# A change to a kernel

A Trainium2 kernel in raw Bass. Each change is traced through the code before it is run; then its result is given, and at the end why.

## The inputs

From the reference program:

~~~python
D_MODEL = 1024
BATCH = 1
SEQ = 512
DEPTH = 2
N_MIXERS = 2
PLE_DIM = 256
ATT_HEADS = 16
ATT_HEAD_DIM = 64
ATT_WIDTH = ATT_HEADS * ATT_HEAD_DIM
QUERY_BLOCK = 128
REC_HEADS = 8
REC_KEY_DIM = 128
REC_VAL_DIM = 128
REC_WIDTH = REC_HEADS * REC_KEY_DIM
REC_VWIDTH = REC_HEADS * REC_VAL_DIM
CHUNK = 64
N_ATT_LAYERS = (DEPTH + 1) // 2
N_REC_LAYERS = DEPTH // 2
EPS = 1e-6
DEPTH_2 = 1
HEAD_DIM = 64
N_HEADS_A = 8
N_HEADS_B = 8
WIDTH_A = N_HEADS_A * HEAD_DIM
WIDTH_B = N_HEADS_B * HEAD_DIM
ROPE_DIM = HEAD_DIM // 4
ROPE_THETA = 500000.0
IDX_HEADS = 8
IDX_DIM = 64
TOPK_MAX = 256
BLOCK_Q = 128
D_FF = 4 * D_MODEL
IN_SPLITS = (WIDTH_A, WIDTH_A, WIDTH_A,
             WIDTH_B, WIDTH_B, WIDTH_B,
             IDX_HEADS * IDX_DIM, IDX_DIM,
             IDX_HEADS,
             D_MODEL, D_MODEL)
IN_COLS = sum(IN_SPLITS)
_drawn_inputs = setup_inputs
def setup_inputs(seed=0):
    out = dict(first_inputs(seed))
    for name, value in second_inputs(seed + 1).items():
        if name != "x":
            out[name + "_2"] = value
    return out
def setup_inputs(seed=0):
    import zlib
    import numpy as np
    out = dict(_drawn_inputs(seed))
    spreads = {}
    factors = {'b_ada_2': 4.807, 'g_post_mix_2': 3.677, 'g_pre_ffn_2': 3.712, 'g_post_ffn_2': 3.82}
    for name, (base, spread) in spreads.items():
        noise = np.random.default_rng([zlib.crc32(name.encode()), seed]).standard_normal(out[name].shape)
        drawn = base * np.exp(spread * noise) if base else spread * noise
        out[name] = __import__('jax').numpy.asarray(drawn.astype(out[name].dtype))
    for name, factor in factors.items():
        out[name] = (out[name] * factor).astype(out[name].dtype)
    return out
~~~

## The kernel

This version passes the check below. Parts that the changes do not touch are left out, as marked.

~~~python
from contextlib import ExitStack
import numpy as np
import concourse.bass as bass
from concourse import mybir
P = 128
T = 512
TT = T // P
D = 1024
KT = D // P
G = 512
HD = 64
NEG = -3.0e38
# ... lines 13 to 15 left out
STK_UNIT = [(0, 0), (1, 0), (2, 0), (2, 256)]
STK_COLS = [512, 384, 384]
GATE_A = [3, 7, 0, 4, 1, 5, 2, 6]
# ... lines 19 to 25 stand in the diff
ALU = mybir.AluOpType
# ... lines 27 to 40 stand in the diff
for _name, *_use in STAGES:
# ... lines 42 to 47 stand in the diff
    def mark(self, ins):
        self.n += 1
# ... lines 50 to 52 left out
    def after(self, ins):
        self.mark(ins)
        self.wait()
def build(nc, a):
    ctx = ExitStack()
    with ctx:
        def sb(name, shape, dt=F32):
            return ctx.enter_context(nc.sbuf_tensor(name, shape, dt))
# ... lines 61 to 64 left out
        d_at = nc.sbuf_base
        slot["D"] = sb("slot_D", [P, 4096])
        feat = {x: slot[x][:, :].rearrange("p (k t) -> p k t", k=KT) for x in "ABCD"}
        tok = {x: slot[x][:, :].rearrange("p (t d) -> p t d", t=TT) for x in "ABCD"}
        xh, xl = sb("xh", [P, KT, T], F32R), sb("xl", [P, KT, T], F32R)
        y_at = nc.sbuf_base
        yh = sb("yh", [P, KT, T], F32R)
        yl_at = nc.sbuf_base
        yl = sb("yl", [P, KT, T], F32R)
        wk = nc.alloc_sbuf_tensor_at("work_hi", [P, KT, T], F32, offset=y_at)
        wl = nc.alloc_sbuf_tensor_at("work_lo", [P, KT, T], F32, offset=yl_at)
# ... lines 76 to 81 left out
        ev = sb("ev", [P, 4, T])
        grow = sb("gain_row", [P, D])
        mask = sb("causal_mask", [P, T])
        ident = sb("ident", [P, P])
# ... lines 86 to 88 left out
        lbc = sb("lb_cols", [P, 6, KT])
        stat = sb("stat", [P, 64])
# ... lines 91 to 96 stand in the diff
        rope = [slot["D"][:, 2048:2560], slot["D"][:, 2560:3072]]
        rope_t = slot["D"][:, 3200:3264].rearrange("p (a t f) -> p a t f", a=2, t=TT)
# ... lines 99 to 105 stand in the diff
        stk_sp = [[feat["A"][:, 3 * e + u, :] for u in range(3)] for e in range(2)]
        stk_at = [[feat["A"][:, 6, :], feat["A"][:, 7, :], slot["C"][:, 0:G]],
                  [slot["C"][:, j * D:j * D + G] for j in (1, 2, 3)]]
        isc = slot["A"][:, 2048:3328]
# ... lines 110 to 112 left out
            return wk[:, 6 + tile, :] if tile < 2 else feat["A"][:, tile - 2, :]
        r_f2 = wk[:, 0:4, :].rearrange("p a (b c) -> p (a b) c", b=2)
        r_tree = wl[:, 0:4, :].rearrange("p a (b c) -> p (a b) c", b=2)
# ... lines 116 to 128 stand in the diff
        bank_full, bank_free = sem("bank_full"), sem("bank_free")
        ev_free, hi_done = sem("ev_free"), sem("hi_done")
# ... lines 131 to 133 left out
        S = {}
        def sg(name):
            if name not in S:
                S[name] = sem(name)
            return S[name]
# ... lines 139 to 235 left out
        def _(pe):
# ... lines 237 to 267 left out
            def groups(name, count, kinds, skip=0, **kw):
                n0, c0 = BASE[name][0] + 4 * skip, BASE[name][1] + 2 * skip
                for g in range(count):
                    group(n0 + 4 * g, c0 + 2 * g, kinds, **kw)
            def transposes(name, src, ready, tiles=KT, skip=0):
                n0 = BASE[name][0]
                pe.wait_ge(*ready)
                for k in range(tiles):
                    n = n0 + k
                    pe.wait_ge(bank_free, n + 1)
                    for t in range(TT):
                        tr = pe.transpose(bank(n)[:, t * P:t * P + P], src[:, t, k * P:k * P + P], ident[:, :])
                    tr.then_inc(bank_full, 1)
            def split_of(name):
                return ev_free, BASE[name][2] + 4
            def beside(x, tile, k):
                c = BASE[x][1] + tile // 2
                cut = slice(tile % 2 * P, tile % 2 * P + P)
                if k == 0:
                    pe.wait_ge(sg(x + "_free"), tile + 1)
                    pe.wait_ge(w_ready, c + 3)
                w_h, w_l = beside_h[c % 2][:, k, cut], beside_l[c % 2][:, k, cut]
                pe.matmul(ps[:, 7, :], w_h, xh[:, k, :], start=k == 0, stop=False)
                pe.matmul(ps[:, 7, :], w_h, xl[:, k, :], start=False, stop=False)
                mm = pe.matmul(ps[:, 7, :], w_l, xh[:, k, :], start=False, stop=k == 7)
                if k == 7:
                    mm.then_inc(sg(x + "_full"), 1)
                    if tile % 2:
# ... lines 296 to 347 stand in the diff
                    mm = pe.matmul(ps[:, 7, 4 * n + c:4 * n + c + 1], ada_acc[n][:, c * P:c * P + P],
                                   one[:, :], start=True, stop=True)
            mm.then_inc(sg("ada_sum"), 1)
            pe.wait_ge(sg("fl_split"), 1)
            for t in range(TT):
                for k in range(KT):
# ... lines 354 to 356 left out
                    mm = pe.matmul(ps[:, 0, 16 * t:16 * t + 16], xl[:, k, cut], wsm_h[:, k, 0:16], start=False, stop=k == KT - 1)
            mm.then_inc(sg("fl_full"), 1)
            pe.wait_ge(sg("fl_rows"), 1)
# ... lines 360 to 370 stand in the diff
                pe.wait_ge(ev_free, BASE[f"pt{l}"][2] + 6)
                for n in range(2):
# ... lines 373 to 380 left out
            pe.sem_inc(sg("rec_full"), 2)
            pe.wait_ge(sg("f_ready"), KT)
# ... lines 383 to 441 left out
            for t in range(TT):
                for k in range(KT):
# ... lines 444 to 447 left out
                    mm = pe.matmul(o, xl[:, k, cut], wsm_h[:, k, :], start=False, stop=k == KT - 1)
            mm.then_inc(sg("ki_full"), 1)
            pe.wait_ge(sg("ki_rows"), 1)
            for t in range(TT):
                mm = pe.transpose(ps[:, 1, t * P:t * P + P], ev[:, 1, t * P:t * P + P], ident[:, :])
            mm.then_inc(sg("ki_turned"), 1)
            pe.wait_ge(sg("ki_ready"), 1)
            for q in range(TT):
                kw = (q + 1) * P
                for hh in range(8):
                    b = 8 * q + hh
                    hs = slice(HD * (hh % 2), HD * (hh % 2) + HD)
# ... lines 460 to 462 left out
                              start=True, stop=True).then_inc(sg("idx_full"), 1)
            pe.wait_ge(sg("idx_relu"), 32)
# ... lines 465 to 475 stand in the diff
            pe.wait_ge(sg("tri_in"), 16)
            for i in range(4):
# ... lines 478 to 499 stand in the diff
                                           stk_sp[e][u][:, o:o + (TT - j2) * P], start=False, stop=j2 == TT - 1)
                        if j < 3:
                            mm.then_inc(sg("stk_r"), 1)
                for unit in range(11, 16):
# ... lines 504 to 518 stand in the diff
            for g in range(4):
                group(n0 + 4 * g, c0 + g, True, act_h=yh, act_l=yl, a0=4 * (g % 2), chunks=1)
            groups("out2", 2, False, ready=(sg("merged"), 0))
            def rows_of(name, col):
                n0 = BASE[name][0]
                for b in range(2):
                    pe.wait_ge(bank_free, n0 + b + 1)
                    for k in range(4):
                        c = modc[:, col + 4 * b + k:col + 4 * b + k + 1]
                        mm = pe.matmul(bank(n0 + b)[:, k * P:k * P + P], c.broadcast_to([P, P]), ident[:, :],
                                       start=True, stop=True)
                    mm.then_inc(bank_full, 1)
# ... lines 531 to 545 left out
        def _(act):
# ... lines 547 to 557 left out
            def high_after(name, d=0):
                high(BASE[name][1] + d + 2)
# ... lines 560 to 572 left out
            def turned_with_gain(name, gains, bias=None, tiles=KT):
                n0, _, u0, _ = BASE[name]
                for k in range(tiles):
                    if gains is None:
                        empty_to_ev(n0 + k, u0 + k)
                    else:
                        empty_to_ev(n0 + k, u0 + k, ACT.Identity, scale=gains[:, k:k + 1],
                                    bias=0.0 if bias is None else bias[:, k:k + 1])
# ... lines 581 to 583 left out
            def empty_groups(name, count, dst, skip=0, **kw):
                for g in range(count):
                    high_after(name, skip // 2 + 2 * g)
                    empty_all(name, 4, lambda m: dst(4 * g + m), skip=skip + 4 * g, **kw)
                    high_after(name, skip // 2 + 2 * g + 1)
            def gated(name, gate, **gain):
                n0, _, u0, _ = BASE[name]
                for m in range(8):
                    act.activation(gate(m), gate(m), ACT.Silu).then_inc(sg(name + "_silu"), 1)
                    empty_to_ev(n0 + m, u0 + m, **gain)
            def token_dst(x, g=0):
                return lambda m: tok[x][:, m % 4, (m // 4 + g) * G:(m // 4 + g) * G + G]
            def emptied_with_squares(l, n0):
                for t in range(TT):
# ... lines 598 to 603 stand in the diff
                turned_with_gain(f"pt{l}", None, tiles=2)
                high_after(f"outb{l}")
# ... lines 606 to 621 left out
                square(f"norm{l + 1}", 3, h, tok["B"], sg(f"pg{l}_h"), 8)
                root(f"norm{l + 1}")
# ... lines 624 to 651 stand in the diff
            high(1)
            act.wait_ge(const_in, 16 * CONSTS)
            act.activation(stat[:, 40:48], stat[:, 32:40], ACT.Silu).then_inc(sg("c_silu"), 1)
            root("norm0")
            turned_with_gain("norm0", gcol[:, 0, :])
# ... lines 657 to 663 stand in the diff
            A.n += 1
# ... lines 665 to 672 stand in the diff
            turned_with_gain("norm1", gcol[:, 1, :])
            empty_groups("qfi1", 2, lambda m: feat["A"][:, m, :])
# ... lines 675 to 681 left out
            act.sem_inc(sg("g1_free"), 1)
            act.wait_ge(sg("f_ready"), KT)
            act.dma_start(ev[:, 0:2, :], a["c_levels"].rearrange("p (a s) -> p a s", a=2)).then_inc(sg("level_in"), 16)
            for i in range(4):
# ... lines 686 to 688 left out
                for e in range(2):
                    act.wait_ge(sg("kd_turned"), 2 * i + (e + 1))
                    act.activation(r_kt[e], ps[:, 3 + e, 0:384], ACT.Copy).then_inc(sg("kd_copied"), 1)
# ... lines 692 to 732 left out
            empty_groups("b2", 1, lambda m: feat["D"][:, m, :], scale=HD ** -0.5)
            empty_groups("b2", 1, lambda m: feat["D"][:, 4 + m, :], skip=4)
# ... lines 735 to 766 stand in the diff
            for g in range(4):
                for m in range(4):
# ... lines 769 to 777 left out
            empty_groups("out2", 1, token_dst("B"))
# ... lines 779 to 810 left out
        def _(dve):
# ... lines 812 to 822 left out
            def split_all(name, dst, tiles=KT, first=0):
                n0, _, u0, s0 = BASE[name]
                for k in range(tiles):
                    split(n0 + k, u0 + k, s0 + k, dst, first + k)
# ... lines 827 to 834 left out
                    dve.tensor_scalar(tok["D"][:, t, :], h[:, t, :], stat[:, 12 + t:13 + t], None, ALU.mult)\
                       .then_inc(sg(name + "_xn"), 1)
            def post(l, last=None):
# ... lines 838 to 841 left out
                    V.after(dve.tensor_tensor(grow[:, :], grow[:, :], slot["C"][:, 0:D], ALU.mult))
                for t in range(TT):
# ... lines 844 to 846 left out
                    dve.tensor_tensor(h[:, t, :], h[:, t, :], y, ALU.add).then_inc(last or sg(f"post{l}"), 1)
            def gated(name, gate):
                n0, _, u0, s0 = BASE[name]
                for m in range(8):
                    dve.wait_ge(sg(name + "_silu"), m + 1)
                    dve.wait_ge(bank_free, n0 + m + 9)
                    e = ev[:, (u0 + m) % 4, :]
                    V.after(dve.tensor_tensor(e, e, gate(m), ALU.mult))
                    split_tile(e, s0 + m, Y, m).then_inc(ev_free, 1)
            def out_and_ple(l):
# ... lines 857 to 861 left out
                for m in range(8):
                    n, t = divmod(m, 4)
                    dve.wait_ge(bank_free, n0 + m + 9)
                    e = ev[:, (u0 + m) % 4, :]
                    hh = h[:, t, n * G:n * G + G]
                    V.after(dve.tensor_tensor(e, e, tok["A"][:, t, n * G:n * G + G], ALU.mult))
# ... lines 868 to 901 stand in the diff
                for n in range(12):
                    acc = ada_acc[n]
                    for c in (2 * n, 2 * n + 1):
# ... lines 905 to 912 left out
                        dve.sem_inc(sg("ada_used"), 1)
                    dve.sem_inc(sg("ada_acc"), 1)
                dve.wait_ge(sg("ada_sum"), 1)
                V.after(dve.tensor_tensor(modc[:, :], modc[:, :], ps[:, 7, 0:48], ALU.add))
                for g, c in ((2, 8), (3, 32)):
                    dve.scalar_tensor_tensor(out=gcol[:, g, :], in0=modc[:, c:c + 8], scalar=1.0, in1=gcol[:, g, :],
                                             op0=ALU.add, op1=ALU.mult).then_inc(sg("gains2"), 1)
# ... lines 920 to 922 left out
            dve.tensor_tensor(lbc[:, 4, :], lbc[:, 1, :], lbc[:, 2, :], ALU.subtract).then_inc(sg("lb_sub"), 1)
# ... lines 924 to 929 left out
            dve.sem_inc(sg("fl_split"), 1)
# ... lines 931 to 936 left out
            dve.sem_inc(sg("fl_rows"), 1)
            dve.wait_ge(sg("fl_turned"), 1)
            C5, C6, C7 = (feat["D"][:, k, :] for k in (5, 6, 7))
# ... lines 940 to 943 left out
            dve.sem_inc(sg("fl_x"), 1)
            dve.wait_ge(sg("fl_ln"), 1)
            V.after(dve.tensor_scalar(C7, C7, 0.0, None, ALU.min))
            V.after(dve.tensor_tensor(C7, C7, C5, ALU.subtract))
# ... lines 948 to 960 stand in the diff
            V.after(dve.reciprocal(lbc[:, 1, :], lbc[:, 0, :]))
# ... lines 962 to 971 left out
            for m in range(8):
                dve.wait_ge(bank_free, n0 + 8 + m + 9)
                e = ev[:, (u0 + m) % 4, :]
                V.mark(dve.tensor_scalar(feat["B"][:, m, :], e, lbc[:, 0, m:m + 1], lbc[:, 1, m:m + 1], ALU.mult, ALU.add))
                V.after(dve.tensor_scalar(feat["C"][:, m, :], e, lbc[:, 5, m:m + 1], lbc[:, 0, m:m + 1], ALU.mult, ALU.add))
                dve.sem_inc(ev_free, 1)
# ... lines 978 to 993 left out
                        V.after(dve.tensor_tensor(q_[e], q_[e], feat["B"][:, 2 * i + e, :], ALU.mult))
# ... lines 995 to 1084 left out
            for q in range(TT):
                kw = (q + 1) * P
                strip = isc[:, KOFF[q]:KOFF[q] + kw]
                for hh in range(8):
# ... lines 1089 to 1094 left out
                    dve.sem_inc(sg("idx_acc"), 1)
# ... lines 1096 to 1098 left out
            for q in range(1, TT):
                kw = (q + 1) * P
                strip, w, e = isc[:, KOFF[q]:KOFF[q] + kw], tw[:, 0:kw], eq[:, 0:kw]
# ... lines 1102 to 1109 left out
                V.after(dve.tensor_scalar(stat[:, 25:26], stat[:, 24:25], -1.0, float(TOPK), ALU.mult, ALU.add))
                V.after(dve.tensor_tensor_scan(strip, e, e, 0.0, ALU.add, ALU.bypass))
# ... lines 1112 to 1120 stand in the diff
                return x.rearrange("p (a c) -> p a c", a=2)[:, :, 0:P] if u == 2 else x[:, 0:P].unsqueeze(1)
            def each(mask_, u):
                return mask_.unsqueeze(1).broadcast_to([P, 2 if u == 2 else 1, P])
# ... lines 1124 to 1148 stand in the diff
            n0, _, u0, s0 = BASE["merge2"]
            for g in range(4):
                for m in range(4):
                    k = 4 * (g // 2) + m
                    dve.wait_ge(bank_free, n0 + 4 * g + m + 9)
                    dve.wait_ge(sg("gates"), KT + (k + 1 if g % 2 else 4 * (g // 2)))
# ... lines 1155 to 1158 left out
                        V.after(dve.tensor_tensor(e, e, feat["D"][:, GATE_B[k], :], ALU.mult))
# ... lines 1160 to 1162 left out
                    dve.sem_inc(ev_free, 1)
# ... lines 1164 to 1193 left out
    sel = np.zeros((P, 16), np.float32)
# ... lines 1195 to 1234 left out
~~~

## The check

Each version is built for the chip and then run in the instruction-level simulator with its race detector on. The run must end, and the outputs must be finite and agree with the reference within bounds. A version can fail by a data race, a semaphore race, a deadlock, NaN or inf, wrong values, a read of memory that it has not written, or a refusal by the build. The simulator fills memory that was never written with NaN and refuses most reads of bytes that still belong to an earlier tile.

## Change 1, to the kernel above

~~~diff
--- before.py
+++ after.py
@@ -19,7 +19,6 @@
 GATE_B = [3, 7, 0, 4, 1, 5, 2, 6]
 TREE = {4: 0, 8: 128, 16: 192, 32: 224, 64: 240, 128: 248}
 KOFF = [0, 128, 384, 768]
-SPREAD = {2: [(), (0,), (1,), (2,), (3,), (4,), (5,), (6, 7)], 4: [(), (0, 1, 2), (3, 4), (5, 6, 7)]}
 F32 = mybir.dt.float32
 F32R = mybir.dt.float32r
 I32 = mybir.dt.int32
@@ -27,14 +26,14 @@
 ACT = mybir.ActivationFunctionType
 AX = mybir.AxisListType
 STAGES = [
-    ("norm0", 8, 0, 8, 8), ("qkv0", 24, 12, 0, 0), ("g0", 0, 4, 0, 0), ("at0", 8, 0, 8, 8),
+    ("norm0", 8, 0, 8, 8), ("qkv0", 24, 12, 0, 0), ("g0", 0, 4, 0, 0),
     ("outa0", 4, 2, 0, 0), ("pt0", 2, 0, 2, 2), ("outb0", 4, 2, 0, 0), ("pj0", 8, 2, 0, 0), ("ht0", 8, 0, 8, 8),
     ("pg0", 8, 4, 8, 0),
     ("norm1", 8, 0, 8, 8), ("qfi1", 24, 12, 8, 0), ("g1", 0, 4, 0, 0), ("at1", 8, 0, 8, 8),
     ("outa1", 4, 2, 0, 0), ("pt1", 2, 0, 2, 2), ("outb1", 4, 2, 0, 0), ("pj1", 8, 2, 0, 0), ("ht1", 8, 0, 8, 8),
     ("pg1", 8, 4, 8, 0),
     ("norm2", 8, 0, 8, 8), ("qi2", 8, 2, 4, 0), ("qka2", 16, 4, 8, 0), ("va2", 4, 2, 0, 0),
-    ("b2", 12, 6, 0, 0), ("ga2", 0, 4, 0, 0), ("at2", 4, 0, 4, 4), ("gb2", 0, 4, 0, 0), ("merge2", 16, 4, 16, 8), ("out2", 8, 4, 0, 0), ("ga2_0", 2, 0, 0, 0),
+    ("b2", 12, 6, 0, 0), ("ga2", 0, 4, 0, 0), ("gb2", 0, 4, 0, 0), ("merge2", 16, 4, 16, 8), ("out2", 8, 4, 0, 0), ("ga2_0", 2, 0, 0, 0),
     ("norm3", 8, 0, 8, 8), ("ffn", 96, 32, 96, 32), ("ga2_1", 2, 0, 0, 0),
 ]
 BASE, _at = {}, [0, 0, 0, 0]
@@ -42,6 +41,8 @@
     BASE[_name] = tuple(_at)
     _at = [a + b for a, b in zip(_at, _use)]
 CHUNKS = _at[1]
+def stk(i, e, u):
+    return 6 * i + 2 * (2 - u) + e + 1
 class Chain:
     def __init__(self, eng, sem):
         self.eng, self.sem, self.n = eng, sem, 0
@@ -91,6 +92,7 @@
         stat2 = sb("stat2", [P, 32])
         bfc = sb("b_f_col", [P, 1])
         sel = sb("head_select", [P, 16])
+        sel_neg = sb("head_select_neg", [P, 16], F32R)
         m8 = sb("max8", [P, 8])
         one = sb("one", [P, 1])
         perm = slot["D"][:, 3072:3200]
@@ -99,7 +101,7 @@
         wsm = slot["D"][:, 0:576].rearrange("p (k n) -> p k n", k=KT)
         wsm_h = nc.alloc_sbuf_tensor_at("w_small_hi", [P, KT, 72], F32R, offset=d_at + 4 * 576)
         wsm_l = nc.alloc_sbuf_tensor_at("w_small_lo", [P, KT, 72], F32R, offset=d_at + 4 * 1152)
-        ada_w = [feat["C"][:, 0:4, :], feat["C"][:, 4:8, :], wl[:, 0:4, :]]
+        ada_w = [wk[:, 0:4, :], wk[:, 4:8, :], wl[:, 0:4, :]]
         ada_acc = [wl[:, j, :] for j in range(4, 8)] + [ev[:, j, :] for j in range(4)] + [feat["D"][:, j, :] for j in range(4, 8)]
         tok_p = slot["C"][:, 0:1024].rearrange("p (t d) -> p t d", t=TT)
         tri, ones, strict, strict_neg = (grow[:, j * P:j * P + P] for j in range(4))
@@ -116,13 +118,12 @@
         r_kt = [wl[:, 4 + e, 0:384] for e in range(2)]
         r_st = [[wl[:, 4 + e, 384:512]] + [wl[:, 6, (2 * e + j) * P:(2 * e + j + 1) * P] for j in range(2)] for e in range(2)]
         r_junk = wl[:, 7, 0:2 * P]
-        bias_q = [nc.alloc_sbuf_tensor_at(f"bias_q{j}", [P, T], F32R, offset=d_at + 2048 * j) for j in range(4)]
         bias_k = nc.alloc_sbuf_tensor_at("bias_k", [P, T], F32R, offset=d_at + 2048 * 4)
-        tok_w = wk[:, :, :].rearrange("p (t a) c -> p t (a c)", t=TT)
-        top_o = wk[:, 4:8, :]
-        a_s, a_p = [wl[:, j, :] for j in (0, 1, 2)], [wl[:, j, :] for j in (3, 4, 5)]
+        fox_s = [[ev[:, e, :], ev[:, 2 + e, :], feat["D"][:, 5 + e, :]] for e in range(2)]
+        fox_p = [[feat["D"][:, 2 * j + e, :] for j in range(2)] for e in range(2)]
+        top_s = [[ev[:, e, :], ev[:, 2 + e, :], wl[:, 4 + e, :]] for e in range(2)]
+        top_p = [[wk[:, 4 + 2 * j + e, :] for j in range(2)] for e in range(2)]
         nmax, esum, rsum = stat[:, 16:24], stat[:, 48:56], stat[:, 56:64]
-        SB, TB, OB = (0, 1, 5), (2, 3), (4, 6)
         ps = ctx.enter_context(nc.psum_tensor("banks", [P, 8, 512], F32))
         w_landed = [sem(f"w_landed{s}") for s in range(2)]
         w_split, w_ready, w_free = sem("w_split"), sem("w_ready"), sem("w_free")
@@ -296,52 +297,55 @@
                         pe.drain().then_inc(w_free, 1)
             def all_banks_free(name):
                 pe.wait_ge(bank_free, BASE[name][0] + 8)
-            def attention(x, pairs, bias, side, tiles, q_of, k_of, v_of):
-                blocks = 8 * pairs
-                for t in range(blocks + 3):
-                    if t < blocks:
-                        hd, q = divmod(t, 4)
-                        hs, kw = slice(HD * (hd % 2), HD * (hd % 2) + HD), (q + 1) * P
-                        if t >= 3:
-                            pe.wait_ge(sg(x + "_max"), t - 2)
-                        mm = pe.matmul(ps[:, SB[t % 3], 0:kw], q_of(hd // 2)[hs, q * P:q * P + P], k_of(hd // 2)[hs, 0:kw],
-                                       start=True, stop=not bias)
+            def attention(x, pairs, bias, side, probs, turned, q_of, k_of, v_of):
+                steps, per = 4 * pairs, pairs // 2
+                units = KT // per
+                for t in range(steps + 3):
+                    if t < steps:
+                        i, q = divmod(t, 4)
+                        kw = (q + 1) * P
+                        banks = [ps[:, 2 * e + t % 2, 0:kw] for e in range(2)]
+                        if t >= 2:
+                            pe.wait_ge(sg(x + "_max"), 2 * (t - 1))
+                        for e in range(2):
+                            hs = slice(HD * e, HD * e + HD)
+                            mm = pe.matmul(banks[e], q_of(i)[hs, q * P:q * P + P], k_of(i)[hs, 0:kw], start=True, stop=not bias)
+                            if not bias:
+                                mm.then_inc(sg(x + "_scores"), 1)
                         if bias:
-                            if q == 0:
-                                pe.wait_ge(sg(x + "_bias"), hd + 1)
-                            mm = pe.matmul(ps[:, SB[t % 3], 0:kw], bias_q[hd % 4][:, q * P:q * P + P],
-                                           bias_k[:, 0:kw], start=False, stop=True)
-                        mm.then_inc(sg(x + "_scores"), 1)
-                    if t < blocks:
-                        steps = 16 // tiles
-                        for k in SPREAD[tiles][t % steps]:
-                            beside(side, t // steps, k)
-                    if 2 <= t < blocks + 2:
+                            for e in range(2):
+                                hs = slice(HD * e, HD * e + HD)
+                                pe.matmul(banks[e], sel_neg[hs, 2 * i + e:2 * i + e + 1].broadcast_to([HD, P]), bias_k[hs, 0:kw],
+                                          start=False, stop=True).then_inc(sg(x + "_scores"), 1)
+                        for k in range(units * (t % per), units * (t % per) + units):
+                            beside(side, t // per, k)
+                    if 2 <= t < steps + 2:
                         b = t - 2
-                        pe.wait_ge(sg(x + "_exp"), b + 1)
-                        if b >= 2:
-                            pe.wait_ge(sg(x + "_evac"), b - 1)
-                        for j in range(b % 4 + 1):
-                            mm = pe.transpose(ps[:, TB[b % 2], j * P:j * P + P], a_s[b % 3][:, j * P:j * P + P],
-                                              ident[:, :])
-                        mm.then_inc(sg(x + "_turned"), 1)
+                        for e in range(2):
+                            pe.wait_ge(sg(x + "_norm"), 2 * b + (e + 1))
+                            if b >= 1:
+                                pe.wait_ge(sg(x + "_evac"), 2 * b + e - 1)
+                            for j in range(b % 4 + 1):
+                                mm = pe.transpose(ps[:, 4 + e, j * P:j * P + P], probs[e][b % 3][:, j * P:j * P + P], ident[:, :])
+                            mm.then_inc(sg(x + "_turned"), 1)
                     if t >= 3:
                         b = t - 3
-                        hd, q = divmod(b, 4)
-                        pe.wait_ge(sg(x + "_evac"), b + 1)
-                        if b >= 2:
-                            pe.wait_ge(sg(x + "_out"), b - 1)
+                        i, q = divmod(b, 4)
+                        if q == 0 and i >= 1:
+                            pe.wait_ge(sg(x + "_out"), i)
+                        pe.wait_ge(sg(x + "_evac"), 2 * b + 2)
                         for j in range(q + 1):
-                            mm = pe.matmul(ps[:, OB[b % 2], 0:HD], a_p[b % 3][:, j * P:j * P + P],
-                                           v_of(j, hd), start=j == 0, stop=j == q)
+                            for e in range(2):
+                                mm = pe.matmul(ps[HD * e:HD * e + HD, 6, q * P:q * P + P], v_of(j, 2 * i + e),
+                                               turned[e][b % 2][:, j * P:j * P + P], start=j == 0, stop=j == q)
                         mm.then_inc(sg(x + "_summed"), 1)
-                pe.wait_ge(sg(x + "_out"), blocks)
-                pe.wait_ge(sg(side + "_free"), tiles * pairs // 2 + 1)
+                pe.wait_ge(sg(x + "_out"), pairs)
+                pe.wait_ge(sg(side + "_free"), KT + 1)
             pe.wait_ge(const_in, 16 * CONSTS)
             transposes("norm0", tok["D"], (sg("norm0_xn"), TT))
             groups("qkv0", 4, True, ready=split_of("norm0"))
             groups("qkv0", 2, False, skip=4)
-            all_banks_free("at0")
+            all_banks_free("outa0")
             pe.wait_ge(sg("ada_acc"), 12)
             for n in range(12):
                 for c in range(4):
@@ -360,11 +364,11 @@
             for t in range(TT):
                 mm = pe.transpose(ps[:, 1, t * P:t * P + P], ev[:, 0, t * P:t * P + P], ident[:, :])
             mm.then_inc(sg("fl_turned"), 1)
-            attention("fox", 8, True, "g0", 2, lambda p: feat["A"][:, p, :], lambda p: feat["B"][:, p, :],
-                      lambda j, hd: tok_w[:, j, HD * hd:HD * hd + HD])
-            transposes("at0", tok["C"], (sg("fox_out"), 64))
+            pe.wait_ge(sg("fox_bias"), 1)
+            attention("fox", 8, True, "g0", fox_s, fox_p, lambda i: feat["A"][:, i, :], lambda i: feat["B"][:, i, :],
+                      lambda j, hd: tok["C"][:, j, HD * hd:HD * hd + HD])
             def out_and_ple(l):
-                groups(f"outa{l}", 1, False, act_h=yh, act_l=yl, ready=split_of(f"at{l}"))
+                groups(f"outa{l}", 1, False, act_h=yh, act_l=yl, ready=split_of("at1") if l else (sg("fox_split"), 0))
                 transposes(f"pt{l}", tok_p, (sg(f"p_in{l}"), 16), tiles=2)
                 groups(f"outb{l}", 1, False, act_h=yh, act_l=yl)
                 n0, c0, _, _ = BASE[f"pj{l}"]
@@ -465,11 +469,9 @@
             n0, c0, _, _ = BASE["b2"]
             for g in range(3):
                 group(n0 + 4 * g, c0 + 2 * g, g < 2)
-            all_banks_free("at2")
-            attention("top", 4, False, "ga2", 4, lambda p: feat["B"][:, p, :], lambda p: feat["B"][:, 4 + p, :],
+            all_banks_free("merge2")
+            attention("top", 4, False, "ga2", top_s, top_p, lambda i: feat["B"][:, i, :], lambda i: feat["B"][:, 4 + i, :],
                       lambda j, hd: tok["C"][:, j, HD * hd:HD * hd + HD])
-            transposes("at2", top_o, (sg("top_out"), 32), tiles=4)
-            all_banks_free("merge2")
             def unit_bank(e, j, t0):
                 u, o = STK_UNIT[j]
                 return ps[:, 3 * e + u, o + (t0 - j) * P:o + (TT - j) * P]
@@ -478,22 +480,22 @@
                 qs, ks = feat["D"][:, i, :], feat["D"][:, 4 + i, :]
                 for unit in range(4):
                     beside("gb2", 2 * i, unit)
-                for e in range(2):
-                    hs = slice(HD * e, HD * e + HD)
-                    if i > 0:
-                        pe.wait_ge(sg("stk_att"), 6 * i - 3 * (1 - e))
-                    for j in reversed(range(TT)):
-                        mm = pe.matmul(unit_bank(e, j, j), ks[hs, j * P:j * P + P], qs[hs, j * P:T],
-                                       start=True, stop=True)
+                for j in reversed(range(TT)):
+                    for e in range(2):
+                        hs, u = slice(HD * e, HD * e + HD), STK_UNIT[j][0]
+                        if i > 0:
+                            pe.wait_ge(sg("stk_att"), stk(i - 1, e, u))
+                        mm = pe.matmul(unit_bank(e, j, j), ks[hs, j * P:j * P + P], qs[hs, j * P:T], start=True, stop=True)
                         if j < 3:
                             mm.then_inc(sg("stk_z"), 1)
                 for unit in range(4, 11):
                     beside("gb2", 2 * i + unit // 8, unit % 8)
-                for e in range(2):
-                    hs = slice(HD * e, HD * e + HD)
-                    for j in reversed(range(TT)):
-                        pe.wait_ge(sg("stk_sp"), 6 * i + (3 * e + 3 - STK_UNIT[j][0]))
+                for j in reversed(range(TT)):
+                    for e in range(2):
+                        hs = slice(HD * e, HD * e + HD)
+                        pe.wait_ge(sg("stk_sp"), stk(i, e, STK_UNIT[j][0]))
                         pe.matmul(unit_bank(e, j, j), ks[hs, j * P:j * P + P], qs[hs, j * P:T], start=True, stop=False)
+                    for e in range(2):
                         for j2 in range(j, TT):
                             u, o = STK_UNIT[j2]
                             mm = pe.matmul(unit_bank(e, j, j2), tri if j2 == j else ones,
@@ -504,15 +506,14 @@
                     beside("gb2", 2 * i + 1, unit % 8)
                 if i > 0:
                     pe.wait_ge(sg("stk_out"), i)
-                for e in range(2):
-                    hs = slice(HD * e, HD * e + HD)
-                    v0 = G + i * P + HD * e
-                    pe.wait_ge(sg("stk_att"), 6 * i + (3 * e + 3))
-                    for j in range(TT):
+                for j in range(TT):
+                    for e in range(2):
+                        hs, v0 = slice(HD * e, HD * e + HD), G + i * P + HD * e
                         u, o = STK_UNIT[j]
+                        pe.wait_ge(sg("stk_att"), stk(i, e, u))
                         mm = pe.matmul(ps[hs, 6, j * P:T], tok["C"][:, j, v0:v0 + HD], stk_at[e][u][:, o:o + (TT - j) * P],
                                        start=j == 0, stop=j == TT - 1)
-                    mm.then_inc(sg("stk_o"), 1)
+                mm.then_inc(sg("stk_o"), 1)
             pe.wait_ge(sg("stk_out"), 4)
             pe.wait_ge(sg("gb2_free"), 9)
             n0, c0, _, _ = BASE["merge2"]
@@ -598,6 +599,8 @@
                     empty(n0 + t, token_dst("B", 1)(t))
                     square(f"post{l}", t, tok["B"], tok["D"], bank_free, n0 + t + 9)
             def out_and_ple(l):
+                if l == 0:
+                    act.wait_ge(sg("fox_out"), 8)
                 act.dma_start(tok_p, a["p"][l, 0].rearrange("(t p) d -> p t d", p=P)).then_inc(sg(f"p_in{l}"), 16)
                 act.dma_start(grow[:, :], a["norm_post"][l].partition_broadcast(P)).then_inc(sg(f"grow{l}"), 16)
                 empty_groups(f"outa{l}", 1, token_dst("B"))
@@ -624,28 +627,33 @@
             def beside(x, tile, dst):
                 act.wait_ge(sg(x + "_full"), tile + 1)
                 act.activation(dst, ps[:, 7, :], ACT.Copy).then_inc(sg(x + "_free"), 1)
-            def attention(x, pairs, side, tiles, dst):
-                blocks, steps = 8 * pairs, 16 // tiles
-                for t in range(blocks + 2):
-                    if t % steps == 0 and 0 < t <= blocks:
-                        beside(side, t // steps - 1, dst(t // steps - 1))
-                    if t % steps == 1 and t // steps % 2 == 0 and t > 1:
-                        high_after(side, t // steps // 2 - 1)
-                    if t < blocks:
-                        b = t
-                        kw = (b % 4 + 1) * P
-                        act.wait_ge(sg(x + "_max"), b + 1)
-                        act.activation(a_s[b % 3][:, 0:kw], a_s[b % 3][:, 0:kw], ACT.Exp, scale=-1.0,
-                                       bias=nmax[:, b % 8:b % 8 + 1], accum_out=esum[:, b % 8:b % 8 + 1])\
-                           .then_inc(sg(x + "_exp"), 1)
+            def attention(x, pairs, side, probs, turned, emptied):
+                steps, per = 4 * pairs, pairs // 2
+                for t in range(steps + 2):
+                    if t % per == 0 and 0 < t <= steps:
+                        emptied(t // per - 1)
+                    if t % per == 1 and t // per % 2 == 0 and t > 1:
+                        high_after(side, t // per // 2 - 1)
+                    if t < steps:
+                        for e in range(2):
+                            x_, c = probs[e][t % 3][:, 0:(t % 4 + 1) * P], 2 * (t % 4) + e
+                            act.wait_ge(sg(x + "_max"), 2 * t + (e + 1))
+                            act.activation(x_, x_, ACT.Exp, scale=-1.0, bias=nmax[:, c:c + 1], accum_out=esum[:, c:c + 1])\
+                               .then_inc(sg(x + "_exp"), 1)
                     if t >= 2:
                         b = t - 2
                         kw = (b % 4 + 1) * P
-                        act.wait_ge(sg(x + "_turned"), b + 1)
-                        if b >= 3:
-                            act.wait_ge(sg(x + "_summed"), b - 2)
-                        act.activation(a_p[b % 3][:, 0:kw], ps[:, TB[b % 2], 0:kw], ACT.Copy)\
-                           .then_inc(sg(x + "_evac"), 1)
+                        for e in range(2):
+                            act.wait_ge(sg(x + "_turned"), 2 * b + (e + 1))
+                            if b >= 2:
+                                act.wait_ge(sg(x + "_summed"), b - 1)
+                            act.activation(turned[e][b % 2][:, 0:kw], ps[:, 4 + e, 0:kw], ACT.Copy).then_inc(sg(x + "_evac"), 1)
+            def gate_of_fox(tile):
+                g, th = feat["A"][:, tile, :], feat["B"][:, tile, :]
+                act.wait_ge(sg("g0_full"), tile + 1)
+                act.activation(g, ps[:, 7, :], ACT.Copy, scale=0.5).then_inc(sg("g0_free"), 1)
+                act.wait_ge(sg("g0_free"), tile + 2)
+                act.activation(th, g, ACT.Tanh).then_inc(sg("g0_tanh"), 1)
             for t in range(TT):
                 square("norm0", t, h, tok["B"], sg("x_in"), 16)
             high(0)
@@ -657,7 +665,7 @@
             act.dma_start(wsm[:, :, 0:16], cols(win0, 4 * D, 16, kn=KT)).then_inc(sg("fl_in"), 16)
             empty_groups("qkv0", 2, lambda m: feat["A"][:, m, :], scale=HD ** -0.5)
             empty_groups("qkv0", 2, lambda m: feat["B"][:, m, :], skip=8)
-            empty_groups("qkv0", 2, lambda m: tok_w[:, m % 4, (m // 4) * G:(m // 4) * G + G], skip=16)
+            empty_groups("qkv0", 2, lambda m: tok["C"][:, m % 4, (m // 4) * G:(m // 4) * G + G], skip=16)
             act.wait_ge(sg("fl_x"), 1)
             A.after(act.activation(feat["D"][:, 5, :], feat["D"][:, 7, :], ACT.Abs))
             act.activation(feat["D"][:, 5, :], feat["D"][:, 5, :], ACT.Exp, scale=-1.0).then_inc(act_self, 1)
@@ -665,8 +673,7 @@
             A.wait()
             act.activation(feat["D"][:, 5, :], feat["D"][:, 5, :], ACT.Ln, bias=1.0).then_inc(sg("fl_ln"), 1)
             act.sem_inc(sg("g0_free"), 1)
-            attention("fox", 8, "g0", 2, lambda tile: feat["A"][:, tile, :])
-            gated("at0", lambda m: feat["A"][:, m, :])
+            attention("fox", 8, "g0", fox_s, fox_p, gate_of_fox)
             act.wait_ge(sg("lb_sub"), 1)
             act.activation(lbc[:, 3:5, :], lbc[:, 3:5, :], ACT.Exp).then_inc(sg("lb_exp"), 1)
             out_and_ple(0)
@@ -735,32 +742,30 @@
             empty_groups("b2", 1, lambda m: tok["C"][:, m, G:D], skip=8)
             act.dma_start(grow[:, 0:512], a["c_stick"]).then_inc(sg("tri_in"), 16)
             act.sem_inc(sg("ga2_free"), 1)
-            attention("top", 4, "ga2", 4, lambda tile: feat["A"][:, tile, :] if tile < 2 else feat["B"][:, GATE_A[tile], :])
-            turned_with_gain("at2", None, tiles=4)
+            attention("top", 4, "ga2", top_s, top_p, lambda tile: beside(
+                "ga2", tile, feat["A"][:, tile, :] if tile < 2 else feat["B"][:, GATE_A[tile], :]))
             for k in range(KT):
                 src = feat["A"][:, GATE_A.index(k), :] if GATE_A.index(k) < 2 else feat["B"][:, k, :]
                 act.activation(feat["B"][:, k, :], src, ACT.Sigmoid).then_inc(sg("gates"), 1)
             act.wait_ge(sg("gates"), KT)
             for i in range(4):
-                for e in range(2):
-                    for u in (2, 1, 0):
-                        act.wait_ge(sg("stk_z"), 6 * i + (3 * e + 3 - u))
-                        w = STK_COLS[u]
-                        act.activation(stk_sp[e][u][:, 0:w], ps[:, 3 * e + u, 0:w], ACT.Abs).then_inc(sg("stk_abs"), 1)
-                    for u in (2, 1, 0):
-                        act.wait_ge(sg("stk_abs"), 6 * i + (3 * e + 3 - u))
-                        x = stk_sp[e][u][:, 0:STK_COLS[u]]
-                        act.activation(x, x, ACT.Exp, scale=-1.0).then_inc(sg("stk_exp"), 1)
-                for e in range(2):
-                    for u in (2, 1, 0):
-                        act.wait_ge(sg("stk_exp"), 6 * i + (3 * e + 3 - u))
-                        x = stk_sp[e][u][:, 0:STK_COLS[u]]
-                        act.activation(x, x, ACT.Ln, bias=1.0).then_inc(sg("stk_ln"), 1)
-                for e in range(2):
-                    for u in (2, 1, 0):
-                        act.wait_ge(sg("stk_arg"), 6 * i + (3 * e + 3 - u))
-                        w = STK_COLS[u]
-                        act.activation(stk_at[e][u][:, 0:w], ps[:, 3 * e + u, 0:w], ACT.Exp).then_inc(sg("stk_att"), 1)
+                units = [(e, u) for u in (2, 1, 0) for e in range(2)]
+                for e, u in units:
+                    act.wait_ge(sg("stk_z"), stk(i, e, u))
+                    w = STK_COLS[u]
+                    act.activation(stk_sp[e][u][:, 0:w], ps[:, 3 * e + u, 0:w], ACT.Abs).then_inc(sg("stk_abs"), 1)
+                for e, u in units:
+                    act.wait_ge(sg("stk_abs"), stk(i, e, u))
+                    x = stk_sp[e][u][:, 0:STK_COLS[u]]
+                    act.activation(x, x, ACT.Exp, scale=-1.0).then_inc(sg("stk_exp"), 1)
+                for e, u in units:
+                    act.wait_ge(sg("stk_exp"), stk(i, e, u))
+                    x = stk_sp[e][u][:, 0:STK_COLS[u]]
+                    act.activation(x, x, ACT.Ln, bias=1.0).then_inc(sg("stk_ln"), 1)
+                for e, u in units:
+                    act.wait_ge(sg("stk_arg"), stk(i, e, u))
+                    w = STK_COLS[u]
+                    act.activation(stk_at[e][u][:, 0:w], ps[:, 3 * e + u, 0:w], ACT.Exp).then_inc(sg("stk_att"), 1)
                 high_after("gb2", i)
             act.wait_ge(sg("gb2_moved"), 2)
             n0, _, u0, _ = BASE["merge2"]
@@ -868,34 +873,41 @@
                     V.after(dve.tensor_tensor(hh, hh, e, ALU.add))
                     dve.sem_inc(ev_free, 1)
                     dve.sem_inc(sg(f"pg{l}_h"), 1)
-            def attention(x, pairs, strip, out, bias, side, tiles):
-                def head_bias(hd):
-                    dve.tensor_scalar(bias_q[hd % 4][:, :], feat["D"][:, 7, :], sel[:, hd:hd + 1], None, ALU.mult)\
-                       .then_inc(sg(x + "_bias"), 1)
-                blocks, steps = 8 * pairs, 16 // tiles
-                if bias:
-                    head_bias(0)
-                    head_bias(1)
-                for t in range(blocks + 4):
-                    if bias and t % 4 == 1 and t // 4 + 2 < 2 * pairs:
-                        head_bias(t // 4 + 2)
-                    if t < blocks:
-                        b = t
-                        kw = (b % 4 + 1) * P
-                        dve.wait_ge(sg(x + "_scores"), b + 1)
-                        if b >= 3:
-                            dve.wait_ge(sg(x + "_turned"), b - 2)
-                        dve.tensor_tensor_reduce(a_s[b % 3][:, 0:kw], ps[:, SB[b % 3], 0:kw], strip(b % 4), -1.0,
-                                                 -NEG, ALU.add, ALU.min, nmax[:, b % 8:b % 8 + 1])\
-                           .then_inc(sg(x + "_max"), 1)
-                    if t >= 4:
-                        b = t - 4
-                        q, o = b % 4, b % 8
-                        dve.wait_ge(sg(x + "_exp"), b + 1)
-                        V.after(dve.reciprocal(rsum[:, o:o + 1], esum[:, o:o + 1]))
-                        dve.wait_ge(sg(x + "_summed"), b + 1)
-                        dve.tensor_scalar(out[:, q, b // 4 * HD:b // 4 * HD + HD], ps[:, OB[b % 2], 0:HD],
-                                          rsum[:, o:o + 1], None, ALU.mult).then_inc(sg(x + "_out"), 1)
+            def attention(x, pairs, strip, probs, output):
+                steps = 4 * pairs
+                for t in range(steps + 4):
+                    if t >= 7 and t % 4 == 3:
+                        output(t // 4 - 1)
+                    if t < steps:
+                        for e in range(2):
+                            c = 2 * (t % 4) + e
+                            kw = (t % 4 + 1) * P
+                            dve.wait_ge(sg(x + "_scores"), 2 * t + (e + 1))
+                            if t >= 3:
+                                dve.wait_ge(sg(x + "_turned"), 2 * t + (e - 5))
+                            dve.tensor_tensor_reduce(probs[e][t % 3][:, 0:kw], ps[:, 2 * e + t % 2, 0:kw], strip(t % 4), -1.0,
+                                                     -NEG, ALU.add, ALU.min, nmax[:, c:c + 1]).then_inc(sg(x + "_max"), 1)
+                    if 1 <= t <= steps:
+                        b = t - 1
+                        c = 2 * (b % 4)
+                        dve.wait_ge(sg(x + "_exp"), 2 * b + 2)
+                        V.after(dve.reciprocal(rsum[:, c:c + 2], esum[:, c:c + 2]))
+                        for e in range(2):
+                            x_ = probs[e][b % 3][:, 0:(b % 4 + 1) * P]
+                            dve.tensor_scalar(x_, x_, rsum[:, c + e:c + e + 1], None, ALU.mult).then_inc(sg(x + "_norm"), 1)
+            def gated_output_of_fox(i):
+                g, w = feat["A"][:, i, :], feat["B"][:, i, :]
+                dve.wait_ge(sg("g0_tanh"), i + 1)
+                V.after(dve.scalar_tensor_tensor(out=g, in0=w, scalar=1.0, in1=g, op0=ALU.add, op1=ALU.mult))
+                dve.wait_ge(sg("fox_summed"), 4 * i + 4)
+                V.after(dve.tensor_tensor(w, ps[:, 6, :], g, ALU.mult))
+                dve.sem_inc(sg("fox_out"), 1)
+                V.after(dve.tensor_copy(yh[:, i, :], w))
+                dve.tensor_tensor(yl[:, i, :], w, yh[:, i, :].bitcast(F32), ALU.subtract).then_inc(sg("fox_split"), 1)
+            def output_of_top(i):
+                dve.wait_ge(sg("top_summed"), 4 * i + 4)
+                V.after(dve.tensor_copy(yh[:, i, :], ps[:, 6, :]))
+                dve.tensor_tensor(yl[:, i, :], ps[:, 6, :], yh[:, i, :].bitcast(F32), ALU.subtract).then_inc(sg("top_out"), 1)
             def modulation():
                 dve.memset(one[:, :], 1.0)
                 dve.wait_ge(sg("c_silu"), 1)
@@ -948,13 +960,11 @@
             V.after(dve.tensor_tensor_scan(C6, C7, C7, 0.0, ALU.add, ALU.bypass))
             V.after(dve.tensor_copy(bias_k[:, :], C6))
             V.after(dve.tensor_tensor(C5, C6, bias_k[:, :].bitcast(F32), ALU.subtract))
-            V.after(dve.tensor_copy(C7[0:32, :], bias_k[0:32, :].bitcast(F32)))
-            V.after(dve.tensor_copy(C7[32:64, :], C5[32:64, :]))
-            V.after(dve.memset(C7[64:128, :], -1.0))
+            V.after(dve.tensor_copy(bias_k[32:64, :], C5[32:64, :]))
             V.after(dve.tensor_copy(bias_k[96:128, :], C5[96:128, :]))
-            V.after(dve.tensor_scalar(bias_k[0:64, :], C5[0:64, :], 0.0, 1.0, ALU.mult, ALU.add))
-            attention("fox", 8, lambda q: mask[:, 384 - q * P:512], tok["C"], True, "g0", 2)
-            gated("at0", lambda m: feat["A"][:, m, :])
+            V.after(dve.tensor_scalar(sel_neg[:, :], sel[:, :], -1.0, None, ALU.mult))
+            dve.sem_inc(sg("fox_bias"), 1)
+            attention("fox", 8, lambda q: mask[:, 384 - q * P:512], fox_s, gated_output_of_fox)
             out_and_ple(0)
             dve.wait_ge(sg("lb_exp"), 1)
             V.after(dve.tensor_tensor(lbc[:, 0, :], lbc[:, 3, :], lbc[:, 4, :], ALU.add))
@@ -1112,9 +1122,8 @@
                 V.after(dve.scalar_tensor_tensor(out=e, in0=strip, scalar=stat[:, 25:26], in1=e, op0=ALU.is_le, op1=ALU.mult))
                 V.after(dve.tensor_tensor(w, w, e, ALU.add))
                 V.after(dve.tensor_scalar(strip, w, 1.0, -NEG, ALU.subtract, ALU.mult))
-            dve.wait_ge(bank_free, BASE["at2"][0] + 8)
-            attention("top", 4, lambda q: isc[:, KOFF[q]:KOFF[q] + (q + 1) * P], top_o, False, "ga2", 4)
-            split_all("at2", Y, tiles=4)
+            dve.wait_ge(bank_free, BASE["merge2"][0] + 8)
+            attention("top", 4, lambda q: isc[:, KOFF[q]:KOFF[q] + (q + 1) * P], top_s, output_of_top)
             dve.wait_ge(sg("tri_in"), 16)
             dve.sem_inc(sg("gb2_free"), 1)
             def diagonals(x, u):
@@ -1124,25 +1133,24 @@
             for i in range(4):
                 dve.wait_ge(sg("gb2_full"), 2 * i + 1)
                 dve.tensor_copy(ev[:, 0, :] if i == 0 else feat["D"][:, i - 1, :], ps[:, 7, :]).then_inc(sg("gb2_free"), 1)
-                for e in range(2):
-                    for u in (2, 1, 0):
-                        dve.wait_ge(sg("stk_ln"), 6 * i + (3 * e + 3 - u))
-                        x, w = stk_sp[e][u], STK_COLS[u]
-                        V.after(dve.scalar_tensor_tensor(out=x[:, 0:w], in0=ps[:, 3 * e + u, 0:w], scalar=0.0,
-                                                         in1=x[:, 0:w], op0=ALU.max, op1=ALU.add))
-                        V.after(dve.tensor_tensor(diagonals(x, u), diagonals(x, u), each(strict, u), ALU.mult))
-                        dve.sem_inc(sg("stk_sp"), 1)
-                for e in range(2):
-                    for u in (2, 1, 0):
-                        dve.wait_ge(sg("stk_r"), 6 * i + (3 * e + 3 - u))
-                        x = diagonals(ps[:, 3 * e + u, :], u)
-                        dve.tensor_tensor(x, x, each(strict_neg, u), ALU.add).then_inc(sg("stk_arg"), 1)
+                units = [(e, u) for u in (2, 1, 0) for e in range(2)]
+                for e, u in units:
+                    dve.wait_ge(sg("stk_ln"), stk(i, e, u))
+                    x, w = stk_sp[e][u], STK_COLS[u]
+                    V.after(dve.scalar_tensor_tensor(out=x[:, 0:w], in0=ps[:, 3 * e + u, 0:w], scalar=0.0,
+                                                     in1=x[:, 0:w], op0=ALU.max, op1=ALU.add))
+                    V.after(dve.tensor_tensor(diagonals(x, u), diagonals(x, u), each(strict, u), ALU.mult))
+                    dve.sem_inc(sg("stk_sp"), 1)
+                for e, u in units:
+                    dve.wait_ge(sg("stk_r"), stk(i, e, u))
+                    x = diagonals(ps[:, 3 * e + u, :], u)
+                    dve.tensor_tensor(x, x, each(strict_neg, u), ALU.add).then_inc(sg("stk_arg"), 1)
                 if i == 3:
                     for j in range(2):
                         dve.tensor_copy(feat["D"][:, 3 + 4 * j, :], ev[:, j, :]).then_inc(sg("gb2_moved"), 1)
                 dve.wait_ge(sg("gb2_full"), 2 * i + 2)
                 dve.tensor_copy(ev[:, 1, :] if i == 0 else feat["D"][:, i + 3, :], ps[:, 7, :]).then_inc(sg("gb2_free"), 1)
-                dve.wait_ge(sg("stk_o"), 2 * i + 2)
+                dve.wait_ge(sg("stk_o"), i + 1)
                 V.after(dve.tensor_copy(yh[:, i + 4, :], ps[:, 6, :]))
                 dve.tensor_tensor(yl[:, i + 4, :], ps[:, 6, :], yh[:, i + 4, :].bitcast(F32), ALU.subtract)\
                    .then_inc(sg("stk_out"), 1)
~~~

### Trace

1. Hunks in order.
- SPREAD is dropped. STAGES loses `at0` (8,0,8,8) and `at2` (4,0,4,4). `stk(i,e,u)` and `sel_neg` [P,16] F32R are added.
- `ada_w` moves from C to wk. `bias_q` and `tok_w` vanish. New: `fox_s` (ev 0..3, D5, D6), `fox_p` (D0..3), `top_s` (ev, wl 4..5), `top_p` (wk 4..7).
- PE attention handles a head pair per step: scores in banks 0..3, turned in 4 and 5, output in 6, side work in 7.
- The ready semaphore of `outa0` becomes `fox_split`. The stick loops on all engines go u-major.
- ACT gets `gate_of_fox`, a `fox_out` wait before the `tok_p` DMA, and V in tok C.
- DVE normalises before the transpose and writes yh/yl from bank 6, in top straight, in fox by way of `w` in B.

2. Stage numbering. `outa0` now starts at 32, where `at0` did, so `all_banks_free("outa0")` waits the same value, 40. Running sums give norm1 66, at1 98, outa1 106, norm2 140, b2 176 and merge2 188. `all_banks_free("merge2")` is 196, which means all 188 earlier banks are emptied. 188 mod 8 is 4, while the old 200 mod 8 was 0, so later stages sit four banks over (if `bank(n)` is taken modulo 8). Printed users go through `bank(n)` or counts. The removed ev counts are 8 and 4, multiples of 4, so `(u0+m) % 4` is unchanged.

3. ada_w in wk. Could wk be live then? Its printed early user was `tok_w`, now gone. The readers of `ada_w` are in DVE's modulation, and the next printed writer of yh is `gated_output_of_fox` on the same queue, later. Slot C no longer receives ada data, so V may land there. Any use in the lines left out cannot be judged.

4. Bias meaning. Old: bias_q rows 0..63 carried F_q and rows 64..127 carried -1, so the score gained F_q - F_k. New: rows 0..31 and 64..95 of bias_k keep the rounded F, rows 32..63 and 96..127 get the remainder from C5. `sel_neg[hs, 2i+e]` over 64 rows gives -F_k high plus low. The old code's use of `sel` on both row halves shows that each half has its ones. F_q is constant in a row and cancels in softmax. C6 is finite, since the kernel before already multiplied it by the zeros of `sel`, through C7 and through `bias_k`. `sem_inc(fox_bias)` follows `V.after`, and PE waits for it. The broadcast stationary has the form that `rows_of` uses.

5. Scores, PE against DVE. At t=0 the banks are 0 and 2; at t=1, 1 and 3; at t=2, 0 and 2 again with `max >= 2`, which is step 0 for both e. At t=31 the wait is 60, steps 0..29. The two row halves write different banks, so the row-tile collision warning is not met. Each bank holds one group, closed before reuse.

6. probs slots. DVE at t=3 waits `turned >= 1+e`, i.e. (b=0, e), before rewriting slot 0. At t=7 it waits 9 and 10: b=4, slot 1, correct. Transposes wait `norm >= 2b+e+1`, and DVE makes that count at t=b+1 after `exp >= 2b+2`. Columns `2*(t%4)+e` recur after four steps. ACT's exp t+4 waits on a max issued after the completed reciprocal of t.

7. Turned side. A transpose into 4+e waits `evac >= 2b+e-1`, exactly (b-1, e). ACT writes `turned[e][b%2]` after `summed >= b-1`, which is b-2 read. PE sums after `evac >= 2b+2`.

8. Output in bank 6. Could interleaved e groups clear each other's bits? The Trainium skill's PSUM page makes the zero region bank × written quadrants. e=0 writes partitions 0..63, e=1 64..127, so they are independent. The q groups are sequential, and clearing bits leaves data alone. At q=0, i≥1, PE waits `out >= i`; in fox that increment follows the completed read, in top it sits on the second read.

9. Deadlock at DVE t=7: `output(0)` needs `summed >= 4`, made in PE step 6 from evac 8 (ACT t=5) and, ahead of it, norm 10 (DVE t=5). PE step 7 then needs out 1, but its score matmuls come earlier. The last calls, t=35 and t=19, lie in `range(steps+4)`. `g0_tanh` 8 comes at ACT t=32. This chain drains.

10. Side tiles. fox: per=4, units=2, eight tiles in 32 steps. top: per=2, units=4, eight in 16. High splits fall at t=9,17,25,33 and 5,9,13,17, all inside the ACT loops. Tile i of fox overwrites A[i] and B[i]; it is full at PE step 4i+3 after that step's scores, and the tensor engine completes matmuls in program order. top tiles 2..7 go to B0,B4,B1,B5,B2,B6: tile 2 is full at step 5 and B0 was last read at step 3; tile 7 at step 15, B6 last read at 11.

11. Gate arithmetic: g=x/2, th=tanh(x/2), (th+1)·g = silu(x). `g0_free >= tile+2` matches the initial 1 plus tile+1 copies, so tanh reads finished data.

12. Early `fox_out`. After the eighth increment DVE still reads w in B7, while ACT may go on to write tok B. Is this a race? ACT's write needs the PE's outa0 bank, whose eight k need `fox_split` through 8, incremented after the yl subtraction. Closed. The `tok_p` DMA into C has `act.wait_ge(sg("fox_out"), 8)`, later than summed 32, so V is read out.

13. Buffers. output_of_top writes wk/wl 0..3, disjoint from top_p (wk 4..7) and top_s (wl 4,5). fox writes all of yh/yl while its q, k, V and probabilities are in A, B, C, D and ev. fox_p overlays wsm, wsm_h and wsm_l, the last two read by PE before fl_full. bias_k is D4, between fox_p and D5. ev's earlier PE readers (ada, fl transposes) finish before `fl_turned`.

14. Stick. Units run (2,e0),(2,e1),(1,e0),(1,e1),(0,e0),(0,e1), and stk gives 1..6 for i=0, 19..24 for i=3. PE increments z and r for j=2,1,0 with e inner: same order. In the second pass j=3 opens and closes both e before j=2 restarts bank u=2, so clearing bits harms nothing. `stk_o` now has one increment, on the last matmul, which completes last; DVE waits i+1. Writes to yh[4..7] come after every top_p read, by top_summed. Merge follows top_out 4 and stk_out 4.

15. Operands: every DVE op has at most one PSUM tensor, and all PSUM writes are 4-byte. sel_neg costs 64 bytes per partition; the space total cannot be formed.

16. No printed line gives a fault. The riskiest new access is ACT overwriting tok B, with feat B[7] inside, after the early `fox_out`; the `fox_split` increment after the yl subtraction closes it. What remains is the hidden users of wk and shifted banks. The forecast is a pass.

Verdict before the run: it passes the check (chance of passing: 83 in 100).

### Result

The version passed the check. It also gave the right result on a Trainium2 chip.

## Why change 1 passed

A near version failed with a data race:

~~~text
RaceCondition: Single-core race (core 0)
WRITE(slot_C) without proper synchronization with prior op READ(slot_C) which is PE instruction #1383, but this WRITE is only synchronized with PE instructions through #1382. The current op is SDMA packets on HWDGE queue of Activation (qActDynamicHW) engines 0,1,2,3,4,5,6,7,8,9,10,11,12,13,14,15 (#1 on engine 0).
Prior Instruction I-2268 :  PE Matmult wait:S[fox_evac]>=62 out=[dt.float32@banks_set+3328:[[4096, 64], [1, 128]]] in=[dt.float32@slot_D_set:[[4096, 128], [1, 128]], dt.float32@slot_C_set+896:[[4096, 128], [1, 64]]] start_tensor_calc=True stop_tensor_calc=False tile_size=(128, 64) tile_position=(0, 0) 
[cut]
~~~

From that version to this one:

~~~diff
--- before.py
+++ after.py
@@ -600,4 +600,6 @@
                     square(f"post{l}", t, tok["B"], tok["D"], bank_free, n0 + t + 9)
             def out_and_ple(l):
+                if l == 0:
+                    act.wait_ge(sg("fox_out"), 8)
                 act.dma_start(tok_p, a["p"][l, 0].rearrange("(t p) d -> p t d", p=P)).then_inc(sg(f"p_in{l}"), 16)
                 act.dma_start(grow[:, :], a["norm_post"][l].partition_broadcast(P)).then_inc(sg(f"grow{l}"), 16)
~~~

The tightest place is the DMA into `tok_p`, columns 0 to 1023 of slot C. This change puts V in `tok["C"]`, whose row block j=0 is the same bytes. The new line `act.wait_ge(sg("fox_out"), 8)` keeps it right. DVE adds the eighth `fox_out` after `fox_summed` 32, so every V read is complete.

Without that line, ACT's last relevant waits in the fox loop are `fox_turned` 64 and `fox_summed` 30. PE makes `fox_turned` 64 at t=33, just before the b=30 sums of the same step. The message fits exactly. The DMA is synchronized through PE #1382, likely that last transpose. The unordered read is #1383, with `S[fox_evac]>=62` (2·30+2), bank column 3328 = 6·512+2·128 (q=2) and slot_C+896 = 64·14 (head 14, j=0).

In the kernel before the change, V lay in `tok_w`. ACT reached `out_and_ple(0)` only after `gated("at0", ...)`, which emptied the banks that PE had filled from `tok["C"]`. The change removed that stage and its ordering.

The rule comes from the message and the code: a DMA write needs a wait that covers the last matmul that reads its bytes. The passing version has it. How the near version behaves on a chip is not run.

The trace in hindsight. The forecast was right. Step 12 decided it: it names `act.wait_ge(sg("fox_out"), 8)` as "later than summed 32, so V is read out". The recount agrees: bases 32, 66, 98, 140, 176 and 188, waits 40 and 196, stk 1..6 and 19..24, loop ends 35 and 19. Step 3 rests on left-out modulation lines, step 4 on the left-out filling of `sel`, and step 12 on the left-out body of `group`. The result settles, for the simulator and in value for the chip, the doubts in step 16 about hidden users of wk and the shifted banks.

To carry over. When a change moves an operand into a buffer that a later DMA refills, and removes the stage between, check that the issuing engine waits on a semaphore raised after the last matmul that reads it; waits on the transposes ahead of that matmul do not cover it.
